# A change to a kernel

A Trainium2 kernel in Tile. Each change is traced through the code before it is run; then its result is given, and at the end why.

## The inputs

From the reference program:

~~~python
D_MODEL = 1024
BATCH = 1
SEQ = 1024
DEPTH = 2
GRID_W = 64
ROPE_THETA = 10000.0
EPS = 1e-6
HEAD_DIM = 64
BLOCK = 128
WINDOW = 128
A_HEADS = 6
A_KV_HEADS = 2
B_HEADS = 6
B_KV_HEADS = 2
C_HEADS = 4
C_NOPE = 64
C_ROPE = 32
C_V = 64
C_Q_RANK = 192
C_KV_RANK = 128
A_W = A_HEADS * HEAD_DIM
A_KV_W = A_KV_HEADS * HEAD_DIM
B_W = B_HEADS * HEAD_DIM
B_KV_W = B_KV_HEADS * HEAD_DIM
C_W = C_HEADS * C_V
MIX_W = A_W + B_W + C_W
IN_SPLITS = (A_W, A_KV_W, A_KV_W, A_W,
             B_W, B_KV_W, B_KV_W, B_W,
             C_Q_RANK, C_KV_RANK, C_ROPE, C_W)
IN_COLS = 2656
kernel_name = "hybrid_parallel_heads_encoder"
_drawn_inputs = setup_inputs
def setup_inputs(seed: int = 0) -> dict:
    key = jax.random.key(seed)
    ks = jax.random.split(key, 13)
    f32 = jnp.float32
    def nrm(k, shape, scale):
        return jax.random.normal(k, shape, f32) * scale
    return {
        "x": nrm(ks[0], (BATCH, SEQ, D_MODEL), 1.0),
        "norm_g": 1.0 + nrm(ks[1], (DEPTH, D_MODEL), 0.02),
        "w_in": nrm(ks[2], (DEPTH, D_MODEL, IN_COLS), D_MODEL ** -0.5),
        "a_q_norm": 1.0 + nrm(ks[3], (DEPTH, HEAD_DIM), 0.02),
        "a_k_norm": 1.0 + nrm(ks[4], (DEPTH, HEAD_DIM), 0.02),
        "b_sink": nrm(ks[5], (DEPTH, B_HEADS), 0.5),
        "c_q_norm": 1.0 + nrm(ks[6], (DEPTH, C_Q_RANK), 0.02),
        "c_kv_norm": 1.0 + nrm(ks[7], (DEPTH, C_KV_RANK), 0.02),
        "c_w_uq": nrm(ks[8], (DEPTH, C_Q_RANK, C_HEADS * (C_NOPE + C_ROPE)), C_Q_RANK ** -0.5),
        "c_w_ukv": nrm(ks[9], (DEPTH, C_KV_RANK, C_HEADS * (C_NOPE + C_V)), C_KV_RANK ** -0.5),
        "w_out": nrm(ks[10], (DEPTH, MIX_W, D_MODEL), MIX_W ** -0.5),
        "final_g": 1.0 + nrm(ks[11], (D_MODEL,), 0.02),
    }
def setup_inputs(seed=0):
    import zlib
    import numpy as np
    out = dict(_drawn_inputs(seed))
    spreads = {}
    factors = {'norm_g': 8.0,
     'a_q_norm': 8.0,
     'a_k_norm': 8.0,
     'b_sink': 8.0,
     'c_q_norm': 8.0,
     'c_kv_norm': 8.0,
     'final_g': 2.829}
    for name, (base, spread) in spreads.items():
        noise = np.random.default_rng([zlib.crc32(name.encode()), seed]).standard_normal(out[name].shape)
        drawn = base * np.exp(spread * noise) if base else spread * noise
        out[name] = __import__('jax').numpy.asarray(drawn.astype(out[name].dtype))
    for name, factor in factors.items():
        out[name] = (out[name] * factor).astype(out[name].dtype)
    return out
~~~

## The kernel

This version passes the check below. Parts that the changes do not touch are left out, as marked.

~~~python
import itertools
from contextlib import ExitStack
import concourse.bass as bass
import concourse.tile as tile
from concourse import mybir
from concourse._compat import with_exitstack
F32 = mybir.dt.float32
F32R = mybir.dt.float32r
AF = mybir.ActivationFunctionType
ALU = mybir.AluOpType
AX = mybir.AxisListType
PSUM = bass.MemoryType.PSUM
DRAM = bass.MemoryType.DRAM
EPS = 1e-6
POOL_PAT = (1, 0)
PV_CHUNK = 2
WBUFS = 4
WV_ST = 2
TAIL = 2
LATE = 1
YB = 2
WST = 3
MW = 5
SPARE = 4
XTB = 1
QAB = 4
QC = 4
OBUFS = 4
GBUFS = 5
C_AT = (2, 3, 5, 6, 8, 9, 11, 13)
WARM = 12
XBUFS = 6
PV_PRIO = 0
SC_PRIO = 0
T_PRIO = 50
PBUFS = 5
SBANKS = 3
TBANKS = 4
OBANKS = 1
# ... lines 40 to 61 left out
):
    nc = tc.nc
    P = 128
    S, D = x.shape[1], x.shape[2]
    DEPTH = norm_g.shape[0]
    NS = S // P
    ND = D // P
    xin = x[0]
    xout = out[0]
    const = ctx.enter_context(tc.tile_pool(name="const", bufs=1))
    small = ctx.enter_context(tc.tile_pool(name="small", bufs=4))
    dram = ctx.enter_context(tc.tile_pool(name="dram", bufs=1, space=DRAM))
    queue_behind = [None]
    in_order = [False]
    last_pow = [None]
    def after(ins, first):
        tc.add_manual_dep(
            ins,
            first.name,
            mybir.DependencyInfo(mybir.DependencyClass.NoSync, mybir.DependencyReason.DATA),
            reason="order",
        )
        return ins
    def dma(dst, src, eng=None):
        a, b = (t.bitcast(F32) if t.dtype == F32R else t for t in (dst, src))
        ins = (eng or nc.sync).dma_start(a, b)
        if queue_behind[0] is not None and eng is None:
            after(ins.ins, queue_behind[0])
        if in_order[0] and eng is None:
            tc.keep_in_program_order(ins)
        return ins.ins
    pinned = [False]
    class Engine:
        def __init__(self, eng):
            self.eng = eng
        def __getattr__(self, op):
            f = getattr(self.eng, op)
            if not pinned[0]:
                return f
            return lambda *a, **k: tc.keep_in_program_order(f(*a, **k))
    V, G, A, T = Engine(nc.vector), Engine(nc.gpsimd), Engine(nc.scalar), Engine(nc.tensor)
    ident = const.tile([P, P], F32, name="ident")
    dma(ident, c_ident)
    mhalf = const.tile([P, 8], F32, name="mhalf")
    nc.vector.memset(mhalf, -0.5)
    zero = const.tile([P, 1], F32, name="zero")
    nc.vector.memset(zero, 0.0)
    def rstd_of(ss, n, name, w):
        ms = small.tile([P, w], F32, tag=f"ms{w}", name=f"ms_{name}")
        V.tensor_scalar(ms, ss, 1.0 / n, EPS, ALU.mult, ALU.add)
        r = small.tile([P, w], F32, tag=f"rs{w}", name=f"rs_{name}")
        last_pow[0] = G.tensor_tensor(out=r, in0=ms, in1=mhalf[:, 0:w], op=ALU.pow).ins
        return r
    def mm3(ps, parts, first=True, last=True):
        for i, (a, b) in enumerate(parts):
            T.matmul(ps, lhsT=a, rhs=b, start=first and i == 0, stop=last and i == len(parts) - 1)
    x_next = [dram.tile([S, D], F32, name=f"x_{l}") for l in range(DEPTH - 1)]
    sc_c = 96.0 ** -0.5
    class Stage:
        def __init__(self, l):
            self.l = l
            self.ph = ExitStack()
            self.p1 = self.ph.enter_context(tc.tile_pool(name=f"p1_{l}", bufs=1, reuse_waits="tile"))
            self.hTh, self.hTl = [], []
            for i in range(2):
                self.hTh.append(self.p1.tile([P, ND, 512], F32R, name=f"hTh{l}_{i}"))
                self.hTl.append(self.p1.tile([P, ND, 512], F32R, name=f"hTl{l}_{i}"))
            self.wcount = 0
        def open_px(self):
            self.px_ = ExitStack()
            self.px = self.px_.enter_context(tc.tile_pool(name=f"px{self.l}", bufs=2, reuse_waits="tile"))
            self.ng = self.px.tile([P, D], F32, name=f"ng{self.l}", bufs=1)
        def norm(self, st, xt, src, junk):
            ss = small.tile([P, 1], F32, tag="ss1", name=f"ss{self.l}_{st}")
            A.activation(junk, src, AF.Square, accum_out=ss)
            r = rstd_of(ss, D, f"x{self.l}_{st}", 1)
            V.scalar_tensor_tensor(xt, src, r[:, 0:1], self.ng, ALU.mult, ALU.mult)
        def turn(self, st, xt, ps_t):
            hf, c0 = st // 4, (st % 4) * P
            for g in range(2):
                pt = ps_t(f"pt{self.l}_{st}_{g}")
                for j in range(4):
                    T.transpose(
                        pt[:, j * P : (j + 1) * P], xt[:, (g * 4 + j) * P : (g * 4 + j + 1) * P], ident
                    )
                hi = self.hTh[hf][:, g * 4 : g * 4 + 4, c0 : c0 + P]
                lo = self.hTl[hf][:, g * 4 : g * 4 + 4, c0 : c0 + P]
                ptv = pt.rearrange("p (j s) -> p j s", j=4)
                A.copy(hi, ptv)
                V.tensor_sub(lo, ptv, hi.bitcast(F32))
        def load_w(self, pieces, hi_eng=None, pool=None):
            ws = [], [], sum(w for _, w in pieces)
            for _ in self.w_steps(ws, pieces, hi_eng, pool):
                pass
            return ws
        def w_steps(self, ws, pieces, hi_eng=None, pool=None):
            his, los, n = ws
            kt = 4 if n <= 256 else 2
            for k0 in range(0, ND, kt):
                self.wcount += 1
                nm = f"{self.l}_{self.wcount}"
                st_ = self.p1.tile([P, 1024], F32, tag="wst", name=f"wst{nm}", bufs=2)
                if pool is None:
                    hi = self.p1.tile([P, 1024], F32R, tag="wh", name=f"wh{nm}", bufs=WBUFS)
                    lo = self.p1.tile([P, 1024], F32R, tag="wl", name=f"wl{nm}", bufs=WBUFS)
                else:
                    hi = pool.tile([P, kt * n], F32R, tag="wh", name=f"wh{nm}", bufs=ND // kt)
                    lo = pool.tile([P, kt * n], F32R, tag="wl", name=f"wl{nm}", bufs=ND // kt)
                st_ = st_.rearrange("p (k c) -> p k c", k=kt)
                hi, lo = (t.rearrange("p (k c) -> p k c", k=kt) for t in (hi, lo))
                o = 0
                for c, w in pieces:
                    self.last_w = dma(
                        st_[:, :, o : o + w],
                        w_in[self.l, k0 * P : (k0 + kt) * P, c : c + w].rearrange("(k p) c -> p k c", p=P),
                    )
                    o += w
                for k in range(0, kt, kt // 2):
                    ks = slice(k, k + kt // 2)
                    f, h, r = st_[:, ks, :n], hi[:, ks, :n], lo[:, ks, :n]
                    if hi_eng is A:
                        A.copy(h, f)
                    else:
                        G.tensor_scalar(h, f, 1.0, 0.0, ALU.mult, ALU.add)
                    V.tensor_tensor(out=r, in0=f, in1=h.bitcast(F32), op=ALU.subtract)
                his += [hi[:, k, :n] for k in range(kt)]
                los += [lo[:, k, :n] for k in range(kt)]
                yield
        def load_wv(self):
            self.wv = self.load_w([(512, 128), (1536, 128)])
    stage = Stage(0)
    for l in range(DEPTH):
        x_src = xin if l == 0 else x_next[l - 1]
        last = l == DEPTH - 1
        x_dst = xout if last else x_next[l]
        d_gate = dram.tile([P, 8, S], F32, name=f"d_gate{l}")
        d_q = {g: dram.tile([NS, 2, P, 3, P], F32R, name=f"d_q{g}{l}") for g in "abc"}
        d_k = {g: dram.tile([2, P, S], F32R, name=f"d_k{g}{l}") for g in "ab"}
        d_kn = dram.tile([2, 2, P, S], F32R, name=f"d_kn{l}")
        d_k3 = dram.tile([2, 64, S], F32R, name=f"d_k3{l}")
        d_vc = dram.tile([P, NS, 4, P], F32R, name=f"d_vc{l}")
        d_o = dram.tile([P, 8, S], F32, name=f"d_o{l}")
        vp_ = ExitStack()
        vp = vp_.enter_context(tc.tile_pool(name=f"vp{l}", bufs=1, side="right", reuse_waits="tile"))
        vAB = vp.tile([P, NS, 4, P], F32R, name=f"vAB{l}")
        with stage.ph as ph:
            p1 = stage.p1
            load_w = stage.load_w
            hTh, hTl = stage.hTh, stage.hTl
            wk = ph.enter_context(tc.tile_pool(name=f"wk{l}", bufs=2, side="right", reuse_waits="tile"))
            ps1 = ph.enter_context(tc.tile_pool(name=f"ps1_{l}", bufs=4, space=PSUM, reuse_waits="tile"))
            def ps_t(name):
                return ps1.tile([P, 512], F32, tag="T", name=name)
            def ps_o(name):
                return ps1.tile([P, 512], F32, tag="O", name=name)
            rope_b = wk.tile([P, NS, 2, 64], F32, name=f"rope_b{l}", bufs=1)
            rope_c = wk.tile([P, NS, 2, 32], F32, name=f"rope_c{l}", bufs=1)
            g_small = wk.tile([P, 448], F32, name=f"gs{l}", bufs=1)
            def gemm_sc(ws, st, name):
                his, los, n = ws
                hf, c0 = st // 4, (st % 4) * P
                ps = ps_o(name)
                for dt in range(ND):
                    wh, wl = his[dt], los[dt]
                    h, lo = hTh[hf][:, dt, c0 : c0 + P], hTl[hf][:, dt, c0 : c0 + P]
                    mm3(ps[:, :n], [(h, wh), (h, wl), (lo, wh)], dt == 0, dt == ND - 1)
                return ps
            def v_rows(st):
                ps = gemm_sc(stage.wv, st, f"pzv{l}_{st}")
                pv_ = ps[:, 0:256].rearrange("p (h d) -> p h d", d=64)
                A.copy(vAB[:, st, :, 0:64], pv_)
                V.tensor_sub(vAB[:, st, :, 64:128], pv_, vAB[:, st, :, 0:64].bitcast(F32))
            if l == 0:
                stage.open_px()
                warm = ps_o("warm")
                for _ in range(WARM):
                    T.matmul(warm[:, 0:P], lhsT=ident, rhs=ident, start=True, stop=True)
                xts = {}
                def load_x(st):
                    xts[st] = stage.px.tile([P, D], F32, tag="xt", name=f"xt{l}_{st}", bufs=XBUFS)
                    queue_behind[0] = dma(xts[st], x_src[st * P : (st + 1) * P, :])
                pinned[0] = True
                def normed(st):
                    junk = stage.px.tile([P, D], F32, tag="junk", name=f"jk{l}_{st}", bufs=1)
                    stage.norm(st, xts[st], xts[st], junk)
                stage.wv = [], [], 256
                steps = stage.w_steps(stage.wv, [(512, 128), (1536, 128)])
                load_x(0)
                dma(stage.ng, norm_g[l].partition_broadcast(P))
                normed(0)
                next(steps)
                stage.turn(0, xts[0], ps_t)
                load_x(1)
                normed(1)
                next(steps)
                for st in range(2, XBUFS):
                    load_x(st)
                for st in range(1, NS):
                    if st < NS - 1:
                        normed(st + 1)
                    stage.turn(st, xts[st], ps_t)
                    v_rows(st - 1)
                    if st + XBUFS - 1 < NS:
                        load_x(st + XBUFS - 1)
                v_rows(NS - 1)
                pinned[0] = False
                stage.px_.close()
            else:
                for st in range(NS):
                    v_rows(st)
                    if st == LATE:
                        stage.turn(NS - 1, stage.xt, ps_t)
                stage.px_.close()
            pa_ = ExitStack()
            pa = pa_.enter_context(tc.tile_pool(name=f"pa{l}", bufs=1, side="right", reuse_waits="tile"))
            pb_ = ExitStack()
            rope_a = pa.tile([P, NS, 2, 64], F32, name=f"rope_a{l}")
# ... lines 279 to 281 left out
            def qk_out(u, g, st, nk):
                qk_split(qk_turn(u, g, st, nk), g, st, nk)
            def qk_turn(u, g, st, nk):
                pt = ps_t(f"pqk{g}{l}_{st}")
                for j in range(3 + nk):
                    T.transpose(pt[:, j * P : (j + 1) * P], u[:, j * P : (j + 1) * P], ident)
                return pt
            def qk_split(pt, g, st, nk):
                nm = f"{g}{l}_{st}"
                n = 3 + nk
                hi = wk.tile([P, 4, P], F32R, tag="qkh", name=f"qkh{nm}")
                lo = wk.tile([P, 4, P], F32R, tag="qkl", name=f"qkl{nm}")
                ptv = pt.rearrange("p (j s) -> p j s", j=4)[:, 0:n, :]
                A.copy(hi[:, 0:n, :], ptv)
                V.tensor_sub(lo[:, 0:n, :], ptv, hi[:, 0:n, :].bitcast(F32))
                for i, (t, eng) in enumerate(((hi, nc.scalar), (lo, None))):
                    dma(d_q[g][st, i], t[:, 0:3, :], eng)
                    if nk:
                        dma(d_k[g][i, :, st * P : (st + 1) * P], t[:, 3, :], eng)
            ws = load_w([(0, 512)])
            tabs = pa.tile([P, NS, 4, 64], F32, name=f"tabs{l}")
            behind = last_pow[0]
            V.tensor_scalar(g_small[:, 0:64], g_small[:, 0:64], 0.125, None, ALU.mult)
            for i in range(2):
                gq = g_small[:, i * 64 : i * 64 + 64]
                ins = G.tensor_tensor(
                    out=tabs[:, :, 2 * i, :],
                    in0=rope_a[:, :, 0, :],
                    in1=gq.unsqueeze(1).to_broadcast([P, NS, 64]),
                    op=ALU.mult,
                )
                after(ins.ins, behind)
                gv = gq.rearrange("p (h a c) -> p h a c", h=2, a=2)
                for a in range(2):
                    for h in range(2):
                        o = h * 32 + a * 16
                        ins = G.tensor_tensor(
                            out=tabs[:, :, 2 * i + 1, o : o + 16],
                            in0=rope_a[:, :, 1, o : o + 16],
                            in1=gv[:, h, 1 - a, :].unsqueeze(1).to_broadcast([P, NS, 16]),
                            op=ALU.mult,
                        )
                        after(ins.ins, behind)
            dma(rope_b, c_rope_b.rearrange("(n p) t d -> p n t d", p=P))
            dma(rope_c, c_rope_c.rearrange("(n p) t d -> p n t d", p=P))
            late, halves = [], []
            def flush(left):
                while len(late) > left:
                    qk_out(*late.pop(0))
            def add_halves():
                for u, t in halves:
                    V.tensor_add(u, t, u)
                halves.clear()
            pinned[0] = True
            pb = pb_.enter_context(tc.tile_pool(name=f"pb{l}", bufs=1, reuse_waits="tile"))
            ws_b = [], [], 512
            steps = stage.w_steps(ws_b, [(1024, 512)], A, pb)
            for st in range(NS):
                nm = f"{l}_{st}"
                ps = gemm_sc(ws, st, f"pza{nm}")
                old = late.pop(0) if len(late) > 1 else None
                pt = qk_turn(*old) if old else None
                z = wk.tile([P, 512], F32, tag="z", name=f"za{nm}", bufs=3)
                t = wk.tile([P, 512], F32, tag="t", name=f"ta{nm}", bufs=3)
                u = wk.tile([P, 512], F32, tag="u", name=f"ua{nm}", bufs=4)
                A.activation(t, ps, AF.Square, scale=0.125)
                A.copy(z, ps)
                ss = small.tile([P, 8], F32, tag="ss8", name=f"ssa{nm}")
# ... lines 350 to 380 left out
            for st in range(NS):
# ... lines 382 to 385 left out
                z = wk.tile([P, 512], F32, tag="z", name=f"zb{nm}", bufs=3)
# ... lines 387 to 390 left out
                t = wk.tile([P, 512], F32, tag="t", name=f"tb{nm}", bufs=3)
                u = wk.tile([P, 512], F32, tag="u", name=f"ub{nm}", bufs=4)
# ... lines 393 to 407 left out
            with ExitStack() as pc_:
                pc = pc_.enter_context(tc.tile_pool(name=f"pc{l}", bufs=1, side="right", reuse_waits="tile"))
                pg = ph.enter_context(tc.tile_pool(name=f"pg{l}", bufs=1, reuse_waits="tile"))
                gz = ph.enter_context(tc.tile_pool(name=f"gz{l}", bufs=2, reuse_waits="tile"))
                uqh = pc.tile([P, 384], F32R, name=f"uqh{l}")
                uql = pc.tile([P, 384], F32R, name=f"uql{l}")
                uqt = pc.tile([P, 384], F32R, name=f"uqt{l}")
                ukh = pc.tile([P, 512], F32R, name=f"ukh{l}")
                ukl = pc.tile([P, 512], F32R, name=f"ukl{l}")
                for i, parts in ((0, ((0, 0, 128),)), (1, ((0, 128, 64), (64, 128, 64)))):
                    s_ = wk.tile([P, 384], F32, tag="t", name=f"uq{l}_{i}", bufs=3)
# ... lines 419 to 430 left out
                s_ = wk.tile([P, 512], F32, tag="t", name=f"uk{l}", bufs=3)
# ... lines 432 to 438 left out
                cT = [
                    [pc.tile([P, 4, 512], F32R, tag=f"cT{i}", name=f"cT{l}_{i}_{hf}", bufs=1) for i in range(2)]
                    for hf in range(2)
                ]
                def c_latent(st):
                    nm = f"{l}_{st}"
                    ps = gemm_sc(ws, st, f"pzc{nm}")
                    cz = wk.tile([P, 512], F32, tag="z", name=f"cz{nm}", bufs=3)
                    ss = small.tile([P, 2], F32, tag="ss2", name=f"ssc{nm}")
                    jk = pc.tile([P, 192], F32, tag="jkc", name=f"jkc{nm}", bufs=2)
                    A.activation(jk, ps[:, 0:192], AF.Square, scale=192.0 ** -0.5, accum_out=ss[:, 0:1])
                    jk2 = pc.tile([P, 192], F32, tag="jkc", name=f"jkd{nm}", bufs=2)
# ... lines 451 to 468 left out
                    kr = pc.tile([P, 64], F32, tag="kr", name=f"kr{nm}", bufs=2)
# ... lines 470 to 482 left out
                def c_turn(st, cz):
                    nm = f"{l}_{st}"
                    cTh, cTl = cT[st // 4]
                    pt = ps_t(f"pct{nm}")
                    for j in range(4):
                        T.transpose(pt[:, j * P : (j + 1) * P], cz[:, j * P : (j + 1) * P], ident)
                    ptv = pt.rearrange("p (j s) -> p j s", j=4)
                    c0 = (st % 4) * P
                    A.copy(cTh[:, :, c0 : c0 + P], ptv)
                    V.tensor_sub(cTl[:, :, c0 : c0 + P], ptv, cTh[:, :, c0 : c0 + P].bitcast(F32))
                def c_project(st):
# ... lines 494 to 499 left out
                    u = wk.tile([P, 384], F32, tag="u", name=f"uc{nm}", bufs=4)
                    A.activation(u, ps[:, 0:384], AF.Copy, scale=sc_c)
                    t = wk.tile([P, 256], F32, tag="t", name=f"tc{nm}", bufs=3)
# ... lines 503 to 517 left out
                    vt = wk.tile([P, 4, P], F32R, tag="t", name=f"vt{nm}", bufs=3)
# ... lines 519 to 522 left out
                def c_keys(hf):
# ... lines 524 to 527 left out
                    for hp in range(2):
# ... lines 529 to 531 left out
                        hi = wk.tile([P, 512], F32R, tag="qkh", name=f"knh{l}_{hp}_{hf}")
                        lo = wk.tile([P, 512], F32R, tag="qkl", name=f"knl{l}_{hp}_{hf}")
# ... lines 534 to 537 left out
                def gate_units(c0, m0, w, ws):
                    his, los, _ = ws
                    for hf in range(2):
                        for m in range(w // P):
# ... lines 542 to 547 left out
                            g = gz.tile([P, 512], F32, tag="g", name=f"g{l}_{m0 + m}_{hf}")
# ... lines 549 to 571 left out
            pg2 = ph.enter_context(tc.tile_pool(name=f"pg2{l}", bufs=1, reuse_waits="tile"))
# ... lines 573 to 579 left out
        queue_behind[0] = stage.last_w
        with ExitStack() as ph:
            ps2 = wa_.enter_context(tc.tile_pool(name=f"ps2_{l}", bufs=2, space=PSUM, reuse_waits="tile"))
            at = ph.enter_context(tc.tile_pool(name=f"at{l}", bufs=2, reuse_waits="tile"))
            cv = ph.enter_context(tc.tile_pool(name=f"cv{l}", bufs=1, reuse_waits="tile"))
            qg = ph.enter_context(tc.tile_pool(name=f"qg{l}", bufs=4, reuse_waits="tile"))
            ck = ph.enter_context(tc.tile_pool(name=f"ck{l}", bufs=1, reuse_waits="tile"))
            qc = ph.enter_context(tc.tile_pool(name=f"qc{l}", bufs=1, reuse_waits="tile"))
            pk_ = ExitStack()
            pk = pk_.enter_context(tc.tile_pool(name=f"pk{l}", bufs=1, side="right", reuse_waits="tile"))
            pq = pk_.enter_context(tc.tile_pool(name=f"pq{l}", bufs=1, side="right", reuse_waits="tile"))
            tcnt, qcnt = [0], [0]
            def ps_s(name):
                return ps2.tile([P, 512], F32, tag="S", name=name, bufs=SBANKS)
            def ps_t(name):
                return ps2.tile([P, 512], F32, tag="T", name=name, bufs=TBANKS)
            def ps_o(name):
                return ps2.tile([P, 512], F32, tag="O", name=name, bufs=OBANKS)
            def softmax_unit(half, sm, nm):
                nmx = [small.tile([P, 1], F32, tag=f"nmx{c}", name=f"nmx{nm}_{c}") for c in range(2)]
                p = at.tile([P, 1152], F32, tag="p", name=f"p{nm}", bufs=PBUFS)[:, 0:1024]
                for c in range(2):
                    ps = ps_s(f"s{nm}_{c}")
                    half(ps, c)
                    V.tensor_tensor_reduce(
# ... lines 605 to 607 left out
                        -1.0,
                        nmx[0][:, 0:1] if c else 3.0e38,
                        ALU.add,
                        ALU.min,
                        nmx[c],
                    )
                A.activation(p, p, AF.Exp, scale=-1.0, bias=nmx[1][:, 0:1], accum_out=sm)
                return p
            def transposed(p, pth, ptl, g, kts, nm, pool=True):
                for q0 in range(0, kts, 4):
# ... lines 618 to 625 left out
                    if pool and kts == NS and POOL_PAT[tcnt[0] % len(POOL_PAT)] == 1:
                        f = at.tile([P, 4, P], F32, tag="pf", name=f"pf{nm}_{q0}")
                        A.copy(f, ptv)
                        G.tensor_scalar(hi, f, 1.0, 0.0, ALU.mult, ALU.add)
                        G.tensor_tensor(out=lo, in0=f, in1=hi.bitcast(F32), op=ALU.subtract)
                    else:
                        A.copy(hi, ptv)
                        V.tensor_sub(lo, ptv, hi.bitcast(F32))
                    yield 1
            def new_pt(kts, nm):
                n = (kts + 3) // 4
                return (
                    [at.tile([P, 4, 3, P], F32R, tag="pth", name=f"pth{nm}_{i}", bufs=4) for i in range(n)],
                    [at.tile([P, 4, 3, P], F32R, tag="ptl", name=f"ptl{nm}_{i}", bufs=4) for i in range(n)],
                )
            def pv(vs, pth, ptl, ng, nm, done):
                po = ps_o(f"po{nm}")
                n = ng * P
                parts = [(v, t[j // 4][:, j % 4, 0:ng, :]) for j, v in enumerate(vs) for t in (pth, ptl)]
                for i in range(0, len(parts), PV_CHUNK):
                    mm3(po[:, 0:n], parts[i : i + PV_CHUNK], i == 0, i + PV_CHUNK >= len(parts))
                    if i + PV_CHUNK < len(parts):
                        yield
                t = at.tile([64, 384], F32, tag="ohalf", name=f"oh{nm}", bufs=2)
                A.copy(t[:, :n], po[64:128, :n])
                done(po, t)
                yield
            def qstack(g, qt, nm):
                qcnt[0] += 1
                i = qcnt[0] % QAB
                t = (pk if i in (1, 2) else pq).tile([P, 6, P], F32R, tag=f"qst{i}", name=f"qst{nm}")
                t = t.rearrange("p (m a) s -> p m a s", a=2)
                for par, i in ((0, 0), (0, 1), (1, 0), (1, 1)):
                    r0 = 64 * (par ^ i)
                    dma(t[r0 : r0 + 64, :, par, :], d_q[g][qt, i, 64 * par : 64 * par + 64])
                return t
            def divided(gt, sums, n, nm):
                pr = ps_t(f"pr{nm}")
                rc = small.tile([P, 3, 2], F32, tag="rc", name=f"rc{nm}")
                V.reciprocal(rc[:, 0:n, :], sums)
                wide = at.tile([P, 384], F32, tag="rw", name=f"rw{nm}", bufs=1)
                G.tensor_copy(
                    wide[:, 0 : n * P].rearrange("p (m a d) -> p m a d", a=2, d=64),
                    rc[:, 0:n, :].unsqueeze(3).to_broadcast([P, n, 2, 64]),
                )
                for m in range(n):
                    ms = slice(m * P, (m + 1) * P)
                    T.transpose(pr[:, ms], wide[:, ms], ident)
                rb = at.tile([P, 384], F32, tag="rb", name=f"rb{nm}")
                A.copy(rb[:, 0 : n * P], pr[:, 0 : n * P])
                gv = gt.rearrange("p g s -> p (g s)") if len(gt.shape) == 3 else gt
                G.tensor_tensor(out=gv, in0=gv, in1=rb[:, 0 : n * P], op=ALU.mult)
            class Gqa:
                def __init__(self, g, qt, m0):
                    self.g, self.qt, self.m0 = g, qt, m0
                    self.nm = f"{g}{l}_{qt}"
                    self.q = qstack(g, qt, self.nm)
                    self.sm = small.tile([P, 6], F32, tag=f"sm{g}", name=f"sm{self.nm}")
                    self.o = at.tile([P, 3, P], F32, tag="o", name=f"o{self.nm}", bufs=OBUFS)
                def gate(self):
                    self.gt = qg.tile([P, 3, P], F32, tag="gt", name=f"gt{self.nm}", bufs=GBUFS)
                    dma(self.gt, d_gate[:, self.m0 : self.m0 + 3, self.qt * P : (self.qt + 1) * P])
                def head(self, h):
                    return self.q[:, h // 2, h % 2, :]
                def out(self, po, t, kv):
                    tv = t.rearrange("p (g s) -> p g s", g=3)
                    pov = po[:, 0:384].rearrange("p (g s) -> p g s", g=3)
                    for js in ((0, 2), (1,)):
                        h0 = 3 * kv + js[0]
                        r0, m = (h0 % 2) * 64, h0 // 2
                        sl = slice(js[0], js[-1] + 1, 2)
                        V.tensor_add(self.o[r0 : r0 + 64, m : m + len(js), :], pov[0:64, sl, :], tv[:, sl, :])
                def divide(self):
                    divided(self.gt, self.sm.rearrange("p (m a) -> p m a", a=2), 3, self.nm)
                def finish(self):
                    G.tensor_tensor(out=self.o, in0=self.o, in1=self.gt, op=ALU.mult)
                    dma(d_o[:, self.m0 : self.m0 + 3, self.qt * P : (self.qt + 1) * P], self.o)
            def pipeline(units, spare):
                queue = []
                def fill():
                    while queue:
                        with tc.high_priority(PV_PRIO):
                            if next(queue[0], StopIteration) is not StopIteration:
                                return
                        queue.pop(0)
                prev = None
                late = []
                for u in itertools.chain(units, (None,)):
                    if callable(u):
# ... lines 715 to 719 left out
                        continue
                    if u is not None:
                        with tc.high_priority(SC_PRIO):
                            u.scores()
                    fill()
                    queue += late
                    late = []
                    if u is None:
                        for _ in range(SPARE):
                            next(spare, None)
                    if prev is not None:
                        t = prev.turn()
                        while True:
                            with tc.high_priority(T_PRIO):
                                if next(t, None) is None:
                                    break
                            fill()
                        late = [prev.values()]
                    prev = u
                for _ in range(SPARE):
                    next(spare, None)
                queue += late
                while queue:
                    fill()
                for _ in spare:
                    pass
            if True:
                in_order[0] = True
                ks, start = {}, {}
                for g, m0 in (("a", 0), ("b", 3)):
                    start[g] = Gqa(g, 0, m0)
                    for i in range(2):
                        t = pk.tile([P, 2, S], F32R, name=f"k{g}{i}_{l}")
                        for r0 in (0, 64):
                            dma(t[r0 : r0 + 64], d_k[g][i].rearrange("(h d) s -> d h s", h=2))
                        ks[g, i] = t
                sink = pk.tile([P, 6], F32, name=f"sink{l}")
                dma(sink, b_sink[l].partition_broadcast(P))
                mask = pk.tile([P, 384], F32, name=f"mask{l}")
                dma(mask, c_mask)
                class UnitA:
                    def __init__(self, a, kv, g, grp):
                        self.a, self.kv, self.g, self.grp = a, kv, g, grp
                        self.nm = f"{a.nm}_{kv}_{g}"
                    def scores(self):
                        a, kv, h = self.a, self.kv, 3 * self.kv + self.g
                        def half(ps, c):
                            cs = slice(c * 512, (c + 1) * 512)
                            mm3(ps, [(a.head(h), ks["a", 0][:, kv, cs]), (a.head(h), ks["a", 1][:, kv, cs])])
                        self.p = softmax_unit(half, a.sm[:, h : h + 1], self.nm)
                    def turn(self):
                        if self.g == 0:
                            self.grp["pt"] = new_pt(NS, self.nm)
                        return transposed(self.p, *self.grp["pt"], self.g, NS, self.nm)
                    def values(self):
                        kv = self.kv
                        if self.g < 2:
                            return iter(())
                        if kv == 1:
                            self.a.divide()
                        def done(po, t):
                            self.a.out(po, t, kv)
                            if kv == 1:
                                self.a.finish()
                        return pv([vAB[:, j, kv, :] for j in range(NS)], *self.grp["pt"], 3, self.nm, done)
                class UnitB:
                    def __init__(self, b, kv):
                        self.b, self.kv = b, kv
                        self.nm = f"{b.nm}_{kv}"
                        qt = b.qt
                        self.k0, self.k1 = max(qt - 1, 0), min(qt + 2, NS)
                        self.kts = self.k1 - self.k0
                    def scores(self):
                        b, kv, nm, k0, k1 = self.b, self.kv, self.nm, self.k0, self.k1
                        n = self.kts * P
                        mo = (k0 - b.qt + 1) * P
                        mx = small.tile([P, 3], F32, tag="bmx", name=f"bmx{nm}")
                        scs = at.tile([P, 1152], F32, tag="p", name=f"sc{nm}", bufs=PBUFS)
                        scs = [scs[:, g * 384 : (g + 1) * 384] for g in range(3)]
                        for g in range(3):
                            h = 3 * kv + g
                            ps = ps_s(f"s{nm}_{g}")
                            kr_ = slice(k0 * P, k1 * P)
# ... lines 803 to 815 left out
                        nmb = small.tile([P, 3], F32, tag="bnm", name=f"bnm{nm}")
                        V.tensor_tensor(nmb, mx, sk, ALU.max)
                        V.tensor_scalar(nmb, nmb, -1.0, None, ALU.mult)
                        es = small.tile([P, 3], F32, tag="bes", name=f"bes{nm}")
# ... lines 820 to 833 left out
                    def turn(self):
                        self.pt = new_pt(self.kts, self.nm)
                        for g in range(3):
                            yield from transposed(self.scs[g], *self.pt, g, self.kts, f"{self.nm}_{g}")
                    def values(self):
                        if self.kv == 1:
                            self.b.divide()
                        def done(po, t):
                            self.b.out(po, t, self.kv)
                            if self.kv == 1:
                                self.b.finish()
                        vs = [vAB[:, self.k0 + j, 2 + self.kv, :] for j in range(self.kts)]
                        return pv(vs, *self.pt, 3, self.nm, done)
            def ab_done():
                pk_.close()
                vp_.close()
                wa_.oo = wa_.enter_context(tc.tile_pool(name=f"oo{l}", bufs=1, side="right", reuse_waits="tile"))
                wa_.wa = wa_.enter_context(tc.tile_pool(name=f"wa{l}", bufs=1, side="right", reuse_waits="tile"))
# ... lines 852 to 862 left out
            def out_rows(m0, m1, st):
                nm = f"{l}_{st}_{m0}"
                orows[m0, st] = h, lo = [
                    wa_.oo.tile([P, m1 - m0, P], F32R, tag=f"o{t}{m0}", name=f"o{t}{nm}", bufs=1 if m0 else 2)
                    for t in "hl"
                ]
                dma(lo, d_o[:, m0:m1, st * P : (st + 1) * P])
            def out_hl(m0, m1, st):
                if (m0, st) not in orows:
                    out_rows(m0, m1, st)
                h, lo = orows[m0, st]
                A.copy(h, lo.bitcast(F32))
                V.tensor_sub(lo, lo.bitcast(F32), h.bitcast(F32))
            def x_row(st):
                xrows[st] = wa_.wa.tile([P, D], F32, tag="y", name=f"y{l}_{st}", bufs=YB)
                dma(xrows[st], x_src[st * P : (st + 1) * P, :])
            wa_.w = {}
            def load_wo(pool, m, hi_eng=None):
                wa_.w[m] = hi, lo = [pool.tile([P, D], F32R, name=f"wo{t}{l}_{m}") for t in "hl"]
                for c in range(2):
                    cs = slice(c * 512, (c + 1) * 512)
                    st_ = wa_.wa.tile([P, 512], F32, tag="wost", name=f"wost{l}_{m}_{c}", bufs=WST)
                    wo_ins[0] = dma(st_, w_out[l, m * P : (m + 1) * P, cs])
                    if hi_eng is A:
                        A.copy(hi[:, cs], st_)
                    else:
                        G.tensor_scalar(hi[:, cs], st_, 1.0, 0.0, ALU.mult, ALU.add)
                    V.tensor_sub(lo[:, cs], st_, hi[:, cs].bitcast(F32))
            def out_part(st, c, m0, m1):
                if m0 == 0:
                    wa_.ps[st, c] = (ps_o if (2 * st + c) % 4 == 3 else ps_s)(f"pw{l}_{st}_{c}")
                cs = slice(c * 512, (c + 1) * 512)
                for m in range(m0, m1):
                    h, lo = (t[:, m % 6, :] for t in orows[m // 6 * 6, st])
                    wh, wl = (t[:, cs] for t in wa_.w[m])
                    mm3(wa_.ps[st, c], [(h, wh), (h, wl), (lo, wh)], m == 0, m == 7)
                    yield
            wa_.ps = {}
            class KeysC:
                def __init__(self, hp):
                    nm = f"{l}_{hp}"
                    self.k1 = ck.tile([P, 2, S], F32R, tag="k1", name=f"k1_{nm}")
                    self.v = cv.tile([P, NS, 2, P], F32R, tag="vC", name=f"vC{nm}")
                    for r0 in (0, 64):
                        dma(self.k1[r0 : r0 + 64], d_kn[0, hp].rearrange("(h d) s -> d h s", h=2))
                    dma(k2[0:64], d_kn[1, hp].rearrange("(h d) s -> d h s", h=2))
                    if hp == 0:
                        for par in range(2):
                            dma(k2[64:128, par], d_k3[0])
                        G.memset(k3[0:64].bitcast(F32), 0.0)
                        dma(k3[64:128], d_k3[1])
                    dma(self.v, d_vc[:, :, 2 * hp : 2 * hp + 2, :])
            k2 = ck.tile([P, 2, S], F32R, name=f"k2_{l}")
            k3 = ck.tile([P, S], F32R, name=f"k3_{l}")
            class GroupC:
                def __init__(self, ks, hp, q0):
                    self.ks, self.hp = ks, hp
                    self.q0, self.q1 = q0, min(q0 + 3, NS)
                    self.nq = self.q1 - q0
                    self.nm = f"c{l}_{hp}_{q0}"
                    self.n = self.nq * P
                    self.qts = []
                    for qt in range(q0, self.q1):
                        t = qc.tile([P, 2, 2, P], F32R, tag=f"qc{(hp * NS + qt) % QC}", name=f"qc{l}_{hp}_{qt}", bufs=1)
                        for i in range(2):
                            nope = d_q["c"][qt, i, :, hp, :].rearrange("(h d) s -> d h s", h=2)
                            rope = d_q["c"][qt, i, 64 * hp : 64 * hp + 64, 2, :].rearrange("(h d) s -> d h s", h=2)
                            dma(t[64 * i : 64 * i + 64, 0], nope)
                            if i == 0:
                                dma(t[0:64, 1], nope)
                            dma(t[64 + 32 * i : 96 + 32 * i, 1], rope)
                        self.qts.append(t)
                    self.o = at.tile([P, 384], F32, tag="o", name=f"o{self.nm}", bufs=OBUFS)
                    self.sm = small.tile([P, 2, self.nq], F32, tag=f"smc{self.nq}", name=f"sm{self.nm}")
                def gate(self):
                    self.gt = qg.tile([P, 384], F32, tag="gt", name=f"gt{self.nm}", bufs=GBUFS)
                    dma(self.gt[:, 0 : self.n], d_gate[:, 6 + self.hp, self.q0 * P : self.q1 * P])
                def divide(self):
                    divided(self.gt[:, 0 : self.n], self.sm.rearrange("p a g -> p g a"), self.nq, self.nm)
                def finish(self):
                    gt, o = self.gt[:, 0 : self.n], self.o[:, 0 : self.n]
                    G.tensor_tensor(out=o, in0=o, in1=gt, op=ALU.mult)
                    dma(d_o[:, 6 + self.hp, self.q0 * P : self.q1 * P], o)
            class UnitC:
                def __init__(self, c, par, g, grp):
                    self.c, self.par, self.g, self.grp = c, par, g, grp
                    self.tail = c.hp == 1 and 2 - par + 2 * (c.q1 < NS) <= TAIL
                    self.nm = f"{c.nm}_{par}_{g}"
                def scores(self):
                    ks, par, t = self.c.ks, self.par, self.c.qts[self.g]
                    def half(ps, c):
                        cs = slice(c * 512, (c + 1) * 512)
                        stack, mixed = t[:, 0, par, :], t[:, 1, par, :]
                        mm3(ps, [(stack, ks.k1[:, par, cs]), (mixed, k2[:, par, cs]), (mixed, k3[:, cs])])
                    self.p = softmax_unit(half, self.c.sm[:, par, self.g : self.g + 1], self.nm)
                def turn(self):
                    if self.g == 0:
                        self.grp["pt"] = new_pt(NS, self.nm)
                    return transposed(self.p, *self.grp["pt"], self.g, NS, self.nm, not self.tail)
                def values(self):
                    c, par = self.c, self.par
                    if self.g != c.nq - 1:
                        return iter(())
                    if par:
                        c.divide()
                    def done(po, t):
                        n, r0 = c.n, 64 * par
                        V.tensor_add(c.o[r0 : r0 + 64, 0:n], po[0:64, 0:n], t[:, 0:n])
                        if par:
                            c.finish()
                    return pv([c.ks.v[:, j, par, :] for j in range(NS)], *self.grp["pt"], c.nq, self.nm, done)
            def groups_c():
                for hp in range(2):
                    ks = KeysC(hp)
                    for q0 in range(0, NS, 3):
                        c = GroupC(ks, hp, q0)
                        if hp or q0:
                            c.gate()
                        else:
                            c.gate()
                            yield None
                        for par in range(2):
                            grp = {}
                            yield [UnitC(c, par, g, grp) for g in range(c.nq)]
            def units():
                a, b = start["a"], start["b"]
                ahead = Gqa("a", 1, 0), Gqa("b", 1, 3)
                a.gate()
                b.gate()
                cs = groups_c()
                next(cs)
                in_order[0] = False
                for qt in range(NS):
                    if qt:
                        a, b = ahead
                        a.gate()
                        b.gate()
                    for kv in range(2):
                        if kv and 0 < qt < NS - 1:
                            ahead = Gqa("a", qt + 1, 0), Gqa("b", qt + 1, 3)
                        grp = {}
                        for g in range(3):
                            yield UnitA(a, kv, g, grp)
                            if g == 1:
                                yield UnitB(b, kv)
                        if 2 * qt + kv in C_AT:
                            yield from next(cs)
                first = True
                for us in cs:
                    for u in us:
                        yield u
                        if first:
                            yield ab_done
                            first = False
            pipeline(units(), itertools.chain(*(out_part(*sc, 0, MW) for sc in ((0, 0), (0, 1), (1, 0), (1, 1)))))
        queue_behind[0] = None
        if not last:
            stage = Stage(l + 1)
            stage.open_px()
        with ExitStack() as ph:
            ph.enter_context(wa_)
            wb = ph.enter_context(tc.tile_pool(name=f"wb{l}", bufs=1, side="right", reuse_waits="tile"))
            for m in range(MW, 8):
                load_wo(wb, m, A)
            queue_behind[0] = wo_ins[0]
            if last:
                fg = wb.tile([P, D], F32, name="fg", bufs=1)
                dma(fg, final_g.partition_broadcast(P))
            else:
                dma(stage.ng, norm_g[l + 1].partition_broadcast(P))
            for st in range(NS):
                nm = f"{l}_{st}"
# ... lines 1035 to 1041 left out
                if last:
                    ss = small.tile([P, 2], F32, tag="ss2", name=f"ssf{nm}")
                for c in range(2):
                    cs = slice(c * 512, (c + 1) * 512)
                    for _ in out_part(st, c, MW if (st, c) in wa_.ps else 0, 8):
                        pass
                    ps = wa_.ps[st, c]
                    V.tensor_add(y[:, cs], ps, y[:, cs])
                    if last:
                        jk = wb.tile([P, 512], F32, tag="jk", name=f"jkf{nm}_{c}", bufs=2)
                        A.activation(jk, y[:, cs], AF.Square, accum_out=ss[:, c : c + 1])
                        if c == 0:
                            e0 = small.tile([P, 1], F32, tag="e0", name=f"e0{nm}")
                            V.tensor_scalar(e0, ss[:, 0:1], 1.0 / D, EPS, ALU.mult, ALU.add)
                            V.tensor_mul(y[:, cs], y[:, cs], fg[:, cs])
                if last:
                    ms = small.tile([P, 1], F32, tag="ms1", name=f"ms_f{nm}")
                    V.scalar_tensor_tensor(ms, ss[:, 1:2], 1.0 / D, e0, ALU.mult, ALU.add)
                    r = small.tile([P, 1], F32, tag="rs1", name=f"rs_f{nm}")
# ... lines 1061 to 1068 left out
                if not last:
                    xt = stage.px.tile([P, D], F32, tag="xt", name=f"xt{l + 1}_{st}", bufs=XTB)
# ... lines 1071 to 1077 left out
_INS = [
# ... lines 1079 to 1091 left out
_OUTS = [((1, 1024, 1024), "float32")]
# ... lines 1093 to 1095 left out
    def tables(pos, dim):
        e = -np.arange(0, dim, 2, dtype=np.float32) / np.float32(dim)
        inv = (10000.0 ** e.astype(np.float64)).astype(np.float32)
        ang = (pos.astype(np.float32)[:, None] * inv[None, :]).astype(np.float64)
        c, s = np.cos(ang).astype(np.float32), np.sin(ang).astype(np.float32)
        return np.concatenate([c, c], -1), np.concatenate([-s, s], -1)
# ... lines 1102 to 1116 left out
def kernel(**inputs):
# ... lines 1118 to 1126 left out
    for name, a in named:
        arrays[name] = a
        args.append(nc.dram_tensor(name, a.shape, _mybir.dt.from_np(a.dtype), kind="ExternalInput").ap())
    for i, (shape, dtype) in enumerate(_OUTS):
        dt = _mybir.dt.from_np(_np.dtype(dtype))
        args.append(nc.dram_tensor(f"out_{i}_dram", shape, dt, kind="ExternalOutput").ap())
# ... lines 1133 to 1138 left out
~~~

## The check

Each version is built for the chip and then run in the instruction-level simulator with its race detector on. The run must end, and the outputs must be finite and agree with the reference within bounds. A version can fail by a data race, a semaphore race, a deadlock, NaN or inf, wrong values, a read of memory that it has not written, or a refusal by the build. The simulator fills memory that was never written with NaN and refuses most reads of bytes that still belong to an earlier tile. Tile gives a tile its slot at its first write; tiles of one tag take their slots in the order in which the code first writes them, while other ready work may be reordered; a deadlock over slots is found when the kernel is built.

## Change 1, to the kernel above

~~~diff
--- before.py
+++ after.py
@@ -72,7 +72,6 @@
     small = ctx.enter_context(tc.tile_pool(name="small", bufs=4))
     dram = ctx.enter_context(tc.tile_pool(name="dram", bufs=1, space=DRAM))
     queue_behind = [None]
-    in_order = [False]
     last_pow = [None]
     def after(ins, first):
         tc.add_manual_dep(
@@ -87,8 +86,6 @@
         ins = (eng or nc.sync).dma_start(a, b)
         if queue_behind[0] is not None and eng is None:
             after(ins.ins, queue_behind[0])
-        if in_order[0] and eng is None:
-            tc.keep_in_program_order(ins)
         return ins.ins
     pinned = [False]
     class Engine:
@@ -154,7 +151,7 @@
             for _ in self.w_steps(ws, pieces, hi_eng, pool):
                 pass
             return ws
-        def w_steps(self, ws, pieces, hi_eng=None, pool=None):
+        def w_steps(self, ws, pieces, hi_eng=None, pool=None, lo_engs=(0, 0)):
             his, los, n = ws
             kt = 4 if n <= 256 else 2
             for k0 in range(0, ND, kt):
@@ -183,7 +180,7 @@
                         A.copy(h, f)
                     else:
                         G.tensor_scalar(h, f, 1.0, 0.0, ALU.mult, ALU.add)
-                    V.tensor_tensor(out=r, in0=f, in1=h.bitcast(F32), op=ALU.subtract)
+                    (V, G)[lo_engs[k > 0]].tensor_tensor(out=r, in0=f, in1=h.bitcast(F32), op=ALU.subtract)
                 his += [hi[:, k, :n] for k in range(kt)]
                 los += [lo[:, k, :n] for k in range(kt)]
                 yield
@@ -245,7 +242,7 @@
                     junk = stage.px.tile([P, D], F32, tag="junk", name=f"jk{l}_{st}", bufs=1)
                     stage.norm(st, xts[st], xts[st], junk)
                 stage.wv = [], [], 256
-                steps = stage.w_steps(stage.wv, [(512, 128), (1536, 128)])
+                steps = stage.w_steps(stage.wv, [(512, 128), (1536, 128)], lo_engs=(0, 1))
                 load_x(0)
                 dma(stage.ng, norm_g[l].partition_broadcast(P))
                 normed(0)
@@ -256,13 +253,18 @@
                 next(steps)
                 for st in range(2, XBUFS):
                     load_x(st)
+                normed(2)
+                ws_a0 = [], [], 512
+                steps = stage.w_steps(ws_a0, [(0, 512)], lo_engs=(0, 1))
                 for st in range(1, NS):
-                    if st < NS - 1:
-                        normed(st + 1)
                     stage.turn(st, xts[st], ps_t)
+                    if st < NS - 2:
+                        normed(st + 2)
                     v_rows(st - 1)
                     if st + XBUFS - 1 < NS:
                         load_x(st + XBUFS - 1)
+                    if st > 3:
+                        next(steps)
                 v_rows(NS - 1)
                 pinned[0] = False
                 stage.px_.close()
@@ -298,7 +300,7 @@
                     dma(d_q[g][st, i], t[:, 0:3, :], eng)
                     if nk:
                         dma(d_k[g][i, :, st * P : (st + 1) * P], t[:, 3, :], eng)
-            ws = load_w([(0, 512)])
+            ws = load_w([(0, 512)]) if l else ws_a0
             tabs = pa.tile([P, NS, 4, 64], F32, name=f"tabs{l}")
             behind = last_pow[0]
             V.tensor_scalar(g_small[:, 0:64], g_small[:, 0:64], 0.125, None, ALU.mult)
@@ -657,8 +659,8 @@
                 t = t.rearrange("p (m a) s -> p m a s", a=2)
                 for par, i in ((0, 0), (0, 1), (1, 0), (1, 1)):
                     r0 = 64 * (par ^ i)
-                    dma(t[r0 : r0 + 64, :, par, :], d_q[g][qt, i, 64 * par : 64 * par + 64])
-                return t
+                    ins = dma(t[r0 : r0 + 64, :, par, :], d_q[g][qt, i, 64 * par : 64 * par + 64])
+                return t, ins
             def divided(gt, sums, n, nm):
                 pr = ps_t(f"pr{nm}")
                 rc = small.tile([P, 3, 2], F32, tag="rc", name=f"rc{nm}")
@@ -679,7 +681,7 @@
                 def __init__(self, g, qt, m0):
                     self.g, self.qt, self.m0 = g, qt, m0
                     self.nm = f"{g}{l}_{qt}"
-                    self.q = qstack(g, qt, self.nm)
+                    self.q, self.loaded = qstack(g, qt, self.nm)
                     self.sm = small.tile([P, 6], F32, tag=f"sm{g}", name=f"sm{self.nm}")
                     self.o = at.tile([P, 3, P], F32, tag="o", name=f"o{self.nm}", bufs=OBUFS)
                 def gate(self):
@@ -744,7 +746,6 @@
                 for _ in spare:
                     pass
             if True:
-                in_order[0] = True
                 ks, start = {}, {}
                 for g, m0 in (("a", 0), ("b", 3)):
                     start[g] = Gqa(g, 0, m0)
@@ -985,21 +986,22 @@
                             grp = {}
                             yield [UnitC(c, par, g, grp) for g in range(c.nq)]
             def units():
-                a, b = start["a"], start["b"]
-                ahead = Gqa("a", 1, 0), Gqa("b", 1, 3)
-                a.gate()
-                b.gate()
+                start["a"].gate()
+                start["b"].gate()
+                second = Gqa("a", 1, 0), Gqa("b", 1, 3)
+                kept = queue_behind[0]
+                queue_behind[0] = second[1].loaded
                 cs = groups_c()
                 next(cs)
-                in_order[0] = False
+                queue_behind[0] = kept
                 for qt in range(NS):
-                    if qt:
-                        a, b = ahead
+                    if qt == 0:
+                        a, b = start["a"], start["b"]
+                    else:
+                        a, b = second if qt == 1 else (Gqa("a", qt, 0), Gqa("b", qt, 3))
                         a.gate()
                         b.gate()
                     for kv in range(2):
-                        if kv and 0 < qt < NS - 1:
-                            ahead = Gqa("a", qt + 1, 0), Gqa("b", qt + 1, 3)
                         grp = {}
                         for g in range(3):
                             yield UnitA(a, kv, g, grp)
~~~

### Trace

1. The diff, hunk by hunk.
 - `in_order` and its `keep_in_program_order` on DMAs are removed.
 - `w_steps` gains `lo_engs`. The `lo` subtraction of tag `wl` runs on V or G by `k > 0`.
 - The l = 0 `stage.wv` steps use `lo_engs=(0, 1)`.
 - The prologue loop: `normed(2)` comes early, `normed(st + 2)` follows `turn`, and a new `ws_a0` of width 512 is stepped by `next(steps)` for `st > 3`. Tags `wst`, `wh`, `wl` of `p1` are touched.
 - `ws` reuses `ws_a0` when l = 0.
 - `qstack` returns its last DMA, kept as `Gqa.loaded`.
 - `units` reorders gates and `Gqa` creation and sets `queue_behind` around `groups_c`.

2. Engine legality of the moved subtraction. `f` is `st_`, `r` and `h` are SBUF tiles of `p1`; none is in PSUM. The Trainium skill's PSUM page bars GpSimd from PSUM only, and G already writes F32R in the same function. The passing code also runs a G subtract into F32R in `transposed`, from SBUF. Order between G writing `h` and V or G reading it is a tracked dependency on a tile. Closed.

3. Prologue indices. `load_x(0)`, `load_x(1)`, then 2..5. `normed(0)`, `normed(1)`, `normed(2)`. At st = 1: `turn(1)`, `normed(3)`, `v_rows(0)`, `load_x(6)`. At st = 2: `normed(4)`, `load_x(7)`. At st = 4: `normed(6)`, with xts[6] loaded at st = 1. At st = 5: `normed(7)`. At st = 6 and 7 nothing is normed. Every `turn(st)` finds its row normed. xts[6] takes the slot of xts[0], last read by `turn(0)`; xts[7] that of xts[1], last read by `turn(1)`, both earlier. These indices close.

4. Slots of `wh` and `wl`. Both have `bufs=WBUFS`, and `WBUFS = 4`.
 - `stage.wv`: n = 256, so kt = 4, `range(0, 8, 4)` gives two iterations, run by the two early `next(steps)`. Tiles 1 and 2 of each tag, k-tiles 0..3 and 4..7.
 - `ws_a0`: n = 512, so kt = 2, `range(0, 8, 2)` gives four iterations, tiles 3 to 6.
 - `next(steps)` runs at st = 4, 5, 6, 7, one iteration each. Tile 3 at st = 4 and tile 4 at st = 5 take the two free slots.
 - Tile 5 at st = 6 needs the slot of tile 1; tile 6 at st = 7 needs that of tile 2.

5. When is tile 1 released? `gemm_sc(stage.wv, st, ...)` reads `his[dt]` and `los[dt]` for dt 0..7, so every `v_rows` reads both tiles. The last is `v_rows(NS - 1)`, that is `v_rows(7)`, written after the loop ends. Tile 1's `wh` and `wl` slots stay taken until the matmuls of `v_rows(7)` with dt 0..3 are done.

6. Does any instruction that `v_rows(7)` needs stand behind the one waiting for that slot? `pinned[0] = True` holds through the whole loop, so every V, G, A and T instruction passes through `tc.keep_in_program_order`. The V order from st = 6 on:
 - st = 6: `V.tensor_sub(lo, ptv, ...)` of `turn(6)`, twice; `V.tensor_sub` of `v_rows(5)`; then, from `next(steps)`, `V.tensor_tensor(out=r, ...)` for k = 0 of tile 5, since `lo_engs[0]` is 0 and selects V.
 - st = 7: `V.tensor_sub(lo, ptv, ...)` of `turn(7)`, then that of `v_rows(6)`, then the k = 0 subtraction of tile 6.
 - after the loop: V of `v_rows(7)`.
 The tile 5 subtraction writes `wl` tile 5 and reads `wh` tile 5, written by `G.tensor_scalar(h, f, ...)`. Both wait for tile 1's slots, hence for `v_rows(7)`.

7. What does `v_rows(7)` need? Its parts are `[(h, wh), (h, wl), (lo, wh)]` with hf = 1 and c0 = 384: `lo` is `hTl[1][:, dt, 384:512]`. Those columns are written only by `V.tensor_sub(lo, ptv, hi...)` in `turn(7)`, which V's kept order puts behind the tile 5 subtraction. The circle: V subtraction for tile 5 → release of tile 1 → matmuls of `v_rows(7)` → V subtraction of `turn(7)` → V subtraction for tile 5.

8. Could something open the circle? Three ways are tested.
 - Reordering: V is pinned here; the two instructions are both created before `pinned[0] = False`.
 - A spare slot: the only `wh`/`wl` tiles without a `pool` come from `p1`, with bufs 4; no tile of layer 0 was written before `stage.wv`. Tiles 1 and 2 are held and 3 and 4 belong to `ws_a0`, whose readers come in the later `gemm_sc(ws, st, ...)` loop, later still.
 - A finer release than the tile: `gemm_sc` in `v_rows(7)` reads each k-slice of tile 1, so even a slice-by-slice release waits on the first dt matmuls of `v_rows(7)`. The first group's `(lo, wh)` at dt = 0 already needs `turn(7)`'s V result, and that matmul reads `wh` slice 0, so the slot's first bytes are not free earlier.
 The old code ran `load_w([(0, 512)])` after `v_rows(NS - 1)` with the pin off, so its third and fourth tiles waited on work already ahead. The circle stands.

9. G alone: at st = 6 the tile 5 `G.tensor_scalar` stalls, with the `pow` of `normed(7)` ahead of it on G (st = 5). So G by itself would not close a circle; the V entry does.

10. The attention hunks. `qstack` counts: start a and b take i = 1, 2; `second` takes 3, 0; qt = 2 takes 1, 2 after qt = 0's units in code order. `gt` with `GBUFS = 5`: gates a0, b0, the first c group, a1, b1 make five; a2 then waits on a0 or b0, whichever is released first, both finished earlier. `queue_behind[0] = second[1].loaded` orders C's loads behind a DMA that is itself behind `stage.last_w`, with no edge back. Removing `in_order` drops an issue order only; the DMAs' data dependencies remain tracked. `pipeline` is partly left out, and nothing in it bears on step 7.

11. Weighing: the attention hunks and the engine move show no fault. The prologue holds a circle over `wh`/`wl` slots, fixed by the printed `WBUFS = 4`, the pin and the position of `v_rows(7)`; it does not depend on timing. Tile allocates slots at build, so the forecast is a deadlock reported there, before any value could be computed.

Verdict before the run: it deadlocks (chance of passing: 5 in 100).

### Result

The version deadlocked.

~~~text
DeadlockException: Deadlock detected!
Tile wh0_5_493 (needed by I-496, InstTensorScalarPtr from kernel.py::98) is waiting for a slot of tag 'wh' of pool 'p1_0' (bufs=4); all of that tag's slots are held by wh0_1_129, wh0_2_162, wh0_3_387, wh0_4_444.
Tile wst0_7_683 (needed by I-686, InstDMACopy from kernel.py::86) is waiting for a slot of tag 'wst' of pool 'p1_0' (bufs=2); all of that tag's slots are held by wst0_5_492, wst0_6_541.
If the tiles on a line above must be live at the same time, raise bufs= for their tag or give some of them another tag.
  line 1135, in kernel: with _tile.TileContext(nc, schedule_with_timeline_sim=True) as tc:
~~~

## Trying a fix

Steps 4 to 8 found this: wh0_5_493 is tile 5, waiting while wh0_1_129 and wh0_2_162 serve v_rows(7), and wh0_3_387 and wh0_4_444 hold the rest. wst0_7_683 waits behind tiles 5 and 6. The repair must write tiles 5 and 6 after v_rows(7).

~~~diff
--- before.py
+++ after.py
@@ -264,8 +264,10 @@
                     if st + XBUFS - 1 < NS:
                         load_x(st + XBUFS - 1)
-                    if st > 3:
+                    if 3 < st < 6:
                         next(steps)
                 v_rows(NS - 1)
                 pinned[0] = False
+                for _ in steps:
+                    pass
                 stage.px_.close()
             else:
~~~

Tiles 3 and 4 still load inside the loop, into the two free slots. Tiles 5 and 6 come after every reader of tiles 1 and 2 and outside the pin, as the passing code's loads did, so no kept order leads back. No space is added. The remaining risk is a second fault in the attention hunks, whose slot counts and DMA order look sound but whose pipeline is partly left out. Chance of passing: 87 in 100.

The patched version passed the check.

The run confirms that the slot wait is gone and that the attention hunks pass with it; no run tested those hunks alone, and the patched version was not run on a chip. The patch cures the fault for the check. It gives up the places of tiles 5 and 6 inside the pinned loop. "The repair must write tiles 5 and 6 after v_rows(7)" is too strong: a larger `WBUFS` would also free them from waiting, if SBUF has room.

## Why change 1 failed

The rule comes from Tile's slot allocation and the pinned order in the code: a tile that needs a slot may not be placed so that the work which frees the slot, or anything which that work needs, is kept behind the waiter or behind an instruction that depends on it. The message prints the slot waits alone, so the link through V is drawn from the code. Before the change, `load_w([(0, 512)])` stood after `v_rows(NS - 1)` with the pin off, which kept every releaser ahead.

On a chip. The build stops while the instructions are being ordered, so no program exists and nothing reaches a chip.

The trace in hindsight. The forecast was right. Steps 4 to 7 decided it and hold. The message names the `wh` write on G as the waiter; step 6 counts it together with the V subtraction that reads its result. Step 9 found G alone insufficient, which holds, as `turn(7)` and `v_rows(7)` put nothing on G. Step 10 leaned on the partly left-out `pipeline`; the patched version keeps those attention hunks and passed, which settles that doubt for the check.

To carry over. When loads are interleaved into a loop whose engine order is pinned, count the live tiles of the tag against `bufs`, and check that the instruction freeing the oldest slot needs nothing that a pinned engine has placed behind the waiting instruction or behind one that depends on it; here the waiter was on G and the dependent subtraction on V.
